# A change to a kernel

A Trainium2 kernel in raw Bass. Each change is traced through the code before it is run; then its result is given, and at the end why.

## The inputs

From the reference program:

~~~python
D_MODEL = 1024
BATCH = 1
SEQ = 512
DEPTH = 1
CHUNK = 64
Q_BLOCK = 128
PLE_DIM = 256
EPS = 1e-6
NEG_INF = -1e30
MLA_HEADS = 8
MLA_Q_RANK = 256
MLA_KV_RANK = 128
MLA_NOPE = 64
MLA_ROPE = 32
MLA_QK = MLA_NOPE + MLA_ROPE
MLA_V = 64
ROPE_THETA = 10000.0
DIFF_HEADS = 4
DIFF_QK = 64
DIFF_V = 2 * DIFF_QK
MIX_WIDTH = MLA_HEADS * MLA_V + DIFF_HEADS * DIFF_V
NUM_BUCKETS = 32
MAX_DISTANCE = 1024
D_FF = 2816
CONV_WIDTH = 3
OFF_Q_LAT = 0
OFF_KV_LAT = OFF_Q_LAT + MLA_Q_RANK
OFF_K_ROPE = OFF_KV_LAT + MLA_KV_RANK
OFF_DIFF_Q = OFF_K_ROPE + MLA_ROPE
OFF_DIFF_K = OFF_DIFF_Q + DIFF_HEADS * 2 * DIFF_QK
OFF_DIFF_V = OFF_DIFF_K + DIFF_HEADS * 2 * DIFF_QK
IN_COLS = OFF_DIFF_V + DIFF_HEADS * DIFF_V
ATT_HEADS = 8
ATT_HEAD_DIM = 128
KV_LATENT = 256
IDX_HEADS = 8
IDX_DIM = 64
TOPK_MAX = 256
ATT_SCALE = ATT_HEAD_DIM ** -0.5
INDEX_SCALE = (IDX_HEADS ** -0.5) * (IDX_DIM ** -0.5)
DN_HEADS = 8
DN_DK = 128
DN_DV = 128
CONV_WIDTH_2 = 4
N_GROUPS = 4
EXPERT_TOPK = 2
def setup_inputs(seed=0):
    out = dict(first_inputs(seed))
    for name, value in second_inputs(seed + 1).items():
        if name != "x":
            out[name + "_2"] = value
    return out
def setup_inputs(seed=0):
    import zlib
    import numpy as np
    out = dict(_drawn_inputs(seed))
    spreads = {}
    factors = {'q_lat_norm_g': 4.518,
     'kv_lat_norm_g': 3.022,
     'mla_q_norm_g': 3.865,
     'mla_k_norm_g': 3.995,
     'lambda_q2': 7.09,
     'conv_b': 4.727,
     'ple_norm_g': 2.765,
     'b_ada_2': 3.912,
     'kv_norm_g_2': 22.82,
     'dn_norm_g_2': 22.091}
    for name, (base, spread) in spreads.items():
        noise = np.random.default_rng([zlib.crc32(name.encode()), seed]).standard_normal(out[name].shape)
        drawn = base * np.exp(spread * noise) if base else spread * noise
        out[name] = jnp.asarray(drawn.astype(out[name].dtype))
    for name, factor in factors.items():
        out[name] = (out[name] * factor).astype(out[name].dtype)
    return out
~~~

## The kernel

This version passes the check below. Parts that the changes do not touch are left out, as marked.

~~~python
import math
from collections import Counter
from contextlib import ExitStack
import numpy as np
import concourse.bass as bass
from concourse import mybir
ALU = mybir.AluOpType
ACT = mybir.ActivationFunctionType
AX = mybir.AxisListType
F32 = mybir.dt.float32
I32 = mybir.dt.int32
P = 128
SEQ, D = 512, 1024
NT, KD = SEQ // P, D // P
EPS, LN_EPS, NEG = 1e-6, 1e-5, -1e30
# ... lines 16 to 19 left out
LAT = Q_RANK + KV_RANK + ROPE
CHUNK, BUCKETS, MAX_DISTANCE = 64, 32, 1024
# ... lines 22 to 24 left out
LAM_INIT = 0.8 - 0.6 * math.exp(0.0)
# ... lines 26 to 30 left out
EXPERTS, EFF = 32, 512
# ... lines 32 to 59 left out
CONSTS, N_CONST = layout([
# ... lines 61 to 65 left out
COLS, N_COLS = layout([
    ("attn_norm_g", KD), ("ffn_norm_g", KD), ("ple_norm_g", KD), ("q_lat_norm_g", 2),
    ("kv_lat_norm_g", 1), ("kv_norm_g_2", 2), ("c_2", KD), ("conv_b", FT), ("b_ada_2", 48),
    ("conv_w", CONV1 * FT), ("conv_w_2", CONV2 * 24)])
ROWS, N_ROWS = layout([
    ("mla_q_norm_g", QK), ("mla_k_norm_g", QK), ("diff_q_norm_g", 64), ("diff_k_norm_g", 64),
    ("diff_out_norm_g", 128), ("dn_norm_g_2", 128), ("a_log_2", 8), ("dt_bias_2", 8),
    ("lambda_q1", 64), ("lambda_k1", 64), ("lambda_q2", 64), ("lambda_k2", 64)])
def shape_constants():
# ... lines 75 to 105 left out
    half, exact = BUCKETS // 2, BUCKETS // 4
# ... lines 107 to 110 left out
    one_hot = (bucket[None, :] == np.arange(BUCKETS)[:, None]).astype(np.float32)
    return c, one_hot
def build(nc, t, out):
    SC1 = [nc.dram_tensor("relative_bias_lines", (P, DIFF_H, 640), F32, kind="Internal").ap(),
           nc.dram_tensor("x_rows", (SEQ, D), F32, kind="Internal").ap(),
           nc.dram_tensor("expert_rows", (2 * SEQ, D), F32, kind="Internal").ap()]
    bias_line, x_rows, y_rows = SC1
    with ExitStack() as ctx:
        def sem(name):
            return ctx.enter_context(nc.semaphore(name))
# ... lines 121 to 136 left out
        cst = keep(N_CONST)
        col = keep(384)
        row = keep(N_ROWS)
        gate_rows = keep(2, D)
# ... lines 141 to 143 left out
        x = keep(NT, D)
        work = top[0]
        def const(name, *dims):
            a, n = CONSTS[name]
            v = cst[:, a:a + n]
            return v.rearrange("p (a b) -> p a b", a=dims[0]) if dims else v
        def column(name, k=None):
            a, n = COLS[name]
            return col[:, a:a + n] if k is None else col[:, a + k:a + k + 1]
        def rows(name):
            a, n = ROWS[name]
            return row[:, a:a + n]
# ... lines 156 to 162 left out
        stat = tiny(8)
# ... lines 164 to 166 left out
        lam = tiny(4)
# ... lines 168 to 179 left out
        SLOT, SLOTS = 4096, 3
# ... lines 181 to 190 left out
        S1 = areas([("lat", (NT, LAT)), ("dq", (NT, 512)), ("dk", (NT, 512)), ("dv", (NT, 512)),
                    ("kT", (MLA_H, SEQ)), ("v", (NT, 512)), ("yT", (KD, SEQ)),
# ... lines 193 to 197 left out
        rope_t = S1["s"][:, 0, :].rearrange("p (a b c) -> p a b c", a=4, b=8)
        xn = S1["pT"].rearrange("p a b c -> p (a b c)")[:, 0:2 * D].rearrange("p (a b) -> p a b", a=2)
        bias_t = None
        diff_bias = S1["kT"].rearrange("p a b -> p (a b)")[:, 0:4 * 512].rearrange("p (a b) -> p a b", a=4)
        diff_o = S1["v"]
        diff_s = [S1["s"][:, j, :] for j in range(4)] + [S1["lat"].rearrange("p a b -> p (a b)")[:, j * SEQ:(j + 1) * SEQ]
                                                        for j in range(2)]
        staging = place(ring + SLOTS * SLOT, 3, P)
# ... lines 206 to 208 left out
        flat_s = S1["s"].rearrange("p a b -> p (a b)")
        one_hot, rel_table = flat_s[:, 512:1152], flat_s[:, 1152:1156]
        rel_wide = flat_s[:, 1156:1668].rearrange("p (a b) -> p a b", a=4)
        bias_head = S1["yT"].rearrange("p a b -> p (a b)")[:, 0:4 * 640].rearrange("p (a b) -> p a b", a=4)
        S2 = areas([("act", (FT, SEQ)), ("conv", (2, SEQ)),
                    ("sig", (2, SEQ)), ("tmp", (SEQ,)), ("p", (NT, PLE)), ("pleT", (2, SEQ)), ("xn", (2, D))])
        S3 = areas([("qT", (8, SEQ)), ("q_idx", (4, SEQ)), ("k_idx", (SEQ,)), ("small", (NT, 344)),
                    ("kvT", (2, SEQ)), ("kT", (8, SEQ)), ("v", (NT, D)), ("sel", (3, SEQ)),
                    ("score", (SEQ,)), ("s", (3, SEQ)), ("pT", (1, NT, SEQ))])
        S4 = areas([("yT", (8, SEQ)), ("dnT", (8, SEQ)), ("q", (HG, SEQ)), ("k", (HG, SEQ)), ("v", (HG, SEQ)),
# ... lines 219 to 223 left out
        S5 = areas([("yT", (8, SEQ)), ("dnT", (8, SEQ)), ("sig", (4, SEQ)), ("mg", (8, SEQ)), ("tmp", (SEQ,))])
        PLACES, SPARE_AT = 10, (0, 3, 6, 7, 8, 9)
        PLACE_AT = [work - NT * D if i is None else work + i * SLOT for i in (8, 4, 5, 2, 0, None, 6, 7, 3, 1)]
# ... lines 227 to 234 left out
        def down_at(i):
            return place(PLACE_AT[i], EFF // P, D)
        xg = moe(D)
# ... lines 238 to 240 left out
        yb = place(CONSTS["chunk_mask"][0], 2, D)
        ln1_rows, ln1_junk = yb, xg
        y_of = place(PLACE_AT[1], 2 * NT, D)
        ln_rows, tail_y = place(PLACE_AT[4], 2, D), place(PLACE_AT[4] + 2 * D, D)
# ... lines 245 to 260 left out
        w_route = place(M0 + 3 * D, KD, 36)
        flat_T = xgT.rearrange("p a b c -> p (a b c)")
        ge = flat_T[:, 0:2 * NT * (BLOCKS + 1)].rearrange("p (a b) -> p a b", a=2 * NT)
        in_block = flat_T[:, 512:512 + 2 * NT * BLOCKS].rearrange("p (a b) -> p a b", a=2 * NT)
        both_and_none = flat_T[:, 768:768 + (NT + 1) * 32].rearrange("p (a b) -> p a b", a=NT + 1)
        both = both_and_none[:, 0:NT, :]
        wide = flat_T[:, 928:928 + NT * 32].rearrange("p (a b) -> p a b", a=NT)
        picked = flat_T[:, 1152:1152 + 2 * NT * 32].rearrange("p (j a b) -> p j a b", j=2, a=NT)
        over_by = flat_T[:, 1408:1408 + EXPERTS * NT].rearrange("p (a b) -> p a b", a=EXPERTS)
        selected = flat_T[:, 1536:1536 + NT * 32].rearrange("p (a b) -> p a b", a=NT)
        slot_past = flat_T[:, 1088:1088 + BLOCKS]
        slot_hot = xg.rearrange("p (a b) -> p a b", a=2 * NT)
        pairs_of = place(M0 + 3 * D, EXPERTS, EXPERTS)
        assert BLOCKS == EXPERTS
        ints = ctx.enter_context(nc.sbuf_tensor("ints", [P, 3 * BLOCKS + SPARE + 1], I32))
        slot_token = ints[:, 0:BLOCKS]
        order_i = ints[:, BLOCKS:2 * BLOCKS + SPARE]
        slot_to = ints[:, 2 * BLOCKS + SPARE:3 * BLOCKS + SPARE]
        spare_i = ints[:, 3 * BLOCKS + SPARE:3 * BLOCKS + SPARE + 1]
        banks = [ctx.enter_context(nc.psum_tensor(f"bank{i}", [P, 512], F32)) for i in range(8)]
# ... lines 281 to 286 stand in the diff
        ln2_loaded = sem("ln_rows_2_loaded")
        route_loaded = sem("route_weights_loaded")
        w_full = [sem(f"weights_in_slot{i}") for i in range(SLOTS)]
        w_free = sem("weights_used_early")
        dve_step, act_step, pool_step = sem("dve_step"), sem("act_step"), sem("pool_step")
        var_ready, std_ready = sem("variance_ready"), sem("deviation_ready")
        tp_ready = sem("rows_to_transpose_ready")
        s_ready, e_ready, p_ready = sem("scores_masked"), sem("scores_exp"), sem("probabilities_ready")
        silu_in, silu_out = sem("conv_ready"), sem("silu_ready")
        sig_out, sig_used = sem("gates_ready"), sem("gates_used")
        to_act, from_act = sem("dve_to_act"), sem("act_to_dve")
        to_pe = sem("dve_to_pe")
        to_pool, from_pool = sem("dve_to_pool"), sem("pool_to_pe")
        line_out, bias_in = sem("bias_line_written"), sem("bias_loaded")
        x_spilled = sem("x_rows_written")
        expand_loaded = sem("expansion_weights_loaded")
        items = []
        def w3(ap):
            return ap.rearrange("(k p) n -> p k n", p=P)
        def item(name, *loads):
            items.append((name, loads))
        def slot_view(n, k, width, extra=0):
            return place(ring + (n % SLOTS) * SLOT + extra, k, width)
        def add(name, src, k, width):
            n = len(items)
            item(name, (slot_view(n, k, width), w3(src)))
# ... lines 313 to 328 left out
        add("ple_proj", W["w_ple_proj"], 2, D)
# ... lines 330 to 350 left out
        for c in range(2):
            for name, src in (("gate_a", wi2[:, OFF_GATE + c * 512:OFF_GATE + (c + 1) * 512]),
                              ("br_a", W["w_br_att_2"][:, c * 512:(c + 1) * 512]),
                              ("gate_d", wi2[:, OFF_GATE + D + c * 512:OFF_GATE + D + (c + 1) * 512]),
                              ("br_d", W["w_br_dn_2"][:, c * 512:(c + 1) * 512])):
                add(name, src, KD, 512)
# ... lines 357 to 359 left out
        for n, (_, loads) in enumerate(items):
            slot_total[n % SLOTS] += 16 * len(loads)
            slot_need.append(slot_total[n % SLOTS])
# ... lines 363 to 384 left out
        for i, u in enumerate(moe_loads[:n_main]):
            if not free_places:
                free_places.append(place_of_load[load_of[next(released)]])
            at_ = free_places.pop(0)
            load_after.append(holds[at_])
            place_of_load.append(at_)
            holds[at_] = i
        for i in range(n_main, len(moe_loads)):
            at_ = SPARE_AT[(i - n_main) % len(SPARE_AT)]
            load_after.append(holds[at_])
            place_of_load.append(at_)
# ... lines 396 to 398 left out
        turn_of_load = [place_of_load[:i + 1].count(at_) for i, at_ in enumerate(place_of_load)]
        xt_full, xt_taken, x_scaled = sem("x_turned"), sem("x_turned_taken"), sem("x_scaled")
        x_gathered = sem("x_gathered")
        x_back, x_grown = sem("x_rows_read_back"), sem("x_rows_times_alpha")
        mod_written, mod_back = sem("modulation_written"), sem("modulation_by_row")
        place_full = [sem(f"expert_weights_in_place{i}") for i in range(PLACES)]
        gate_full, up_full, silu_done, hb_ready = (sem(n) for n in ("gate_full", "up_full", "silu_done", "hidden"))
        ht_full, ht_taken, y_full = sem("hidden_turned"), sem("hidden_turned_taken"), sem("y_full")
        y0_taken, y1_taken = sem("y_left_taken"), sem("y_right_taken")
        y_stored = [sem(f"y_stored{i}") for i in range(2)]
        y_back = [sem(f"y_gathered{q}") for q in range(NT)]
        x_done, out_stored = sem("x_done"), sem("out_stored")
        tables_ready, experts_known = sem("tables_ready"), sem("experts_known")
        slots_known = sem("slots_known")
        def flat(v):
            return v.rearrange("p a b -> p (a b)")
        def inner_at(v, n):
            return v.to_broadcast([P, v.shape[1], n])
        flat_y = S1["yT"].rearrange("p a b -> p (a b)")
        wq = flat_y[:, 0:1536].rearrange("p (a b) -> p a b", a=2)
# ... lines 419 to 426 stand in the diff
            src = src.rearrange("a b n -> (a b n)") if len(src.shape) == 3 else src.rearrange("a n -> (a n)")
            src = src.rearrange("(r p) -> r p", p=P)
# ... lines 429 to 441 stand in the diff
        def _(pe):
            done = Counter()
            nxt = Counter()
            def bank(ring_name):
                n = done[ring_name]
                free = dve_free if ring_name == "dve" else act_free
                if n >= 4:
                    pe.wait_ge(free, n - 3)
                return banks[n % 4 + (0 if ring_name == "dve" else 4)]
            def full(last, ring_name):
                done[ring_name] += 1
                last.then_inc(dve_full if ring_name == "dve" else act_full, 1)
            def taken(ring_name):
                pe.wait_ge(dve_free if ring_name == "dve" else act_free, done[ring_name])
            def weights(name):
                n = nxt["item"]
                assert items[n][0] == name, (items[n][0], name)
                pe.wait_ge(w_full[n % SLOTS], slot_need[n])
                nxt["item"] += 1
                return [v for v, _ in items[n][1]]
            def used(ring_name=None):
                item_done.append((dve_full, done["dve"]) if ring_name == "dve" else (act_full, done["act"]))
# ... lines 464 to 473 left out
                    full(product(b[:, 0:width], [(lhs[:, k, q * P:(q + 1) * P], w[:, k, at:at + width])
                                                 for k in range(kk)]), ring_name)
            def by_feature(ring_name, w, rhs, tiles, kk=KD):
                for m in range(tiles):
                    b = bank(ring_name)
                    full(product(b[:, :], [(w[:, k, m * P:(m + 1) * P], rhs[:, k, :]) for k in range(kk)]),
                         ring_name)
            def turn(ring_name, sources, width=P):
                b = bank(ring_name)
                for i, s in enumerate(sources):
                    last = pe.transpose(b[0:width, i * P:(i + 1) * P], s, ident)
                full(last, ring_name)
            def turn_x(from_xn):
                for q in range(NT):
                    if from_xn:
                        to_wait(tp_ready)
                        src = xnb[:, q % 2, :]
                    else:
                        src = x[:, q, :]
# ... lines 493 to 504 stand in the diff
                        b = bank("dve")
                        full(pe.matmul(b[:, 0:n], rel_wide[0:BUCKETS, h, :], one_hot[0:BUCKETS, a:a + n],
                                       start=True, stop=True), "dve")
                to_wait(to_pe)
            def modulation_sums(c):
                w = weights("ada")[0]
                b = bank("act")
                for k in range(KD):
                    i = 32 * (k % 4)
                    last = pe.matmul(b[i:i + 32, :], cond_b[:, k, :], w[:, k, :], start=(k < 4), stop=(k >= 4))
                full(last, "act")
                used("act")
                mark["ada", c] = done["act"]
            def modulation(c):
                pe.wait_ge(act_free, mark["ada", c])
                b = bank("dve")
                part = ada_part[:, c % 2, :]
                if c in (4, 5, 10, 11):
                    last = pe.matmul(b[:, :], first_of_32.to_broadcast([P, P]), part, start=True, stop=True)
                else:
# ... lines 525 to 528 left out
            xnb = xn
# ... lines 530 to 535 left out
            for q in range(NT):
                if q == 0:
                    to_wait(to_pe)
                turn("dve", [S1["lat"][:, q, k * P:(k + 1) * P] for k in range(3)])
            taken("dve")
            pe.wait_ge(expand_loaded, 32)
            def head_turns(G, width):
                to_wait(tp_ready)
                u = nxt["unit"]
                nxt["unit"] += 1
                src = heads[:, u % 2, 0:G * width].rearrange("p (g d) -> p g d", g=G)
                per = 4
                for a in range(0, G, per):
                    turn("act", [src[:, a + i, :] for i in range(per)], width)
# ... lines 550 to 570 left out
            def attention(name, qT, kT, K, v_of, out_of, pT):
# ... lines 572 to 577 left out
                def turns(n):
                    h, q = units[n]
                    to_wait(p_ready)
                    src = sbuf[:, n % 3, :]
                    turn("act", [src[:, k * P:(k + 1) * P] for k in range(q + 1)])
# ... lines 583 to 592 left out
                sbuf = (S1 if name == "mla" else S3)["s"]
# ... lines 594 to 608 left out
            attention("mla", hT, S1["kT"], QK,
                      lambda k, h: S1["v"][:, k, h * 64:(h + 1) * 64],
                      lambda b, h: b[64 * (h % 2):64 * (h % 2) + 64, :], S1["pT"])
            for q in range(NT):
                head_turns2 = head_turns
                for _ in range(2):
                    to_wait(tp_ready)
# ... lines 616 to 633 left out
            def diff_values(n):
# ... lines 635 to 637 left out
                full(product(b[:, 0:P], [(S1["pT"][:, n % 2, k, 0:P], S1["dv"][:, k, h * P:(h + 1) * P])
# ... lines 639 to 649 left out
            for q in range(NT):
                to_wait(tp_ready)
                turn("act", [diff_o[:, q, h * P:(h + 1) * P] for h in range(4)])
            taken("act")
            for c in range(2):
                by_token("dve", weights("out")[0], S1["yT"], 512)
                used("dve")
            mark["attention added"] = done["dve"]
            xnb = S2["xn"]
# ... lines 659 to 664 left out
            for c in range(2):
                open_banks = []
                for i, (k0, nk) in enumerate(down_parts):
                    w = weights("down")[0]
                    for q in range(NT):
                        if i == 0:
                            n = done["dve"] + q
                            pe.wait_ge(dve_free, n - 3)
                            open_banks.append(banks[n % 4])
# ... lines 674 to 679 left out
                    if i < 2:
                        last.then_inc(w_free, 1)
                        nxt["wfree"] += 1
                        item_done.append((w_free, nxt["wfree"]))
# ... lines 684 to 691 left out
            item_done.append(None)
# ... lines 693 to 752 left out
            for g in range(2):
                for part in range(3):
                    w = weights("qkv")[0]
                    for i in range(4):
# ... lines 757 to 760 left out
                        if part:
                            to_wait(to_pe)
                            b = bank("act")
                            full(product(b[:, :], [(const("ones"), flat(S4[("tmp", "decay")[i % 2]]))]), "act")
# ... lines 765 to 775 left out
                def result_turn(g):
                    to_wait(tp_ready)
                    turn("act", [result[:, h, :] for h in range(HG)])
                pe.wait_ge(silu_out, FT + 12 * (g + 1))
                for ch in range(NT):
# ... lines 781 to 792 left out
                    for lv in range(6):
                        to_wait(from_pool)
                        turned_at = []
                        for half in HALVES:
# ... lines 797 to 800 left out
                            turned_at.append(done["act"])
# ... lines 802 to 829 left out
            for c in range(2):
                by_feature("act", weights("gate_a")[0], hT, 4)
                used("act")
                by_feature("dve", weights("br_a")[0], S5["yT"], 4)
# ... lines 834 to 877 left out
            pe.matmul(b[:, 0:(NT + 1) * 32], const("upper_strict"), flat(both_and_none), start=True, stop=False)
# ... lines 879 to 896 left out
            def weights_here(n, kind, view):
                out_ = []
                for m in members(SEQUENCE[n]):
                    i = load_of[n, kind, m]
                    pe.wait_ge(place_full[place_of_load[i]], 16 * turn_of_load[i])
                    out_.append(view(place_of_load[i]))
# ... lines 903 to 941 left out
        def _(dve):
            n_of = Counter()
            def V(ins, signal=None):
                signal = dve_step if signal is None else signal
                ins.then_inc(signal, 1)
                n_of[signal] += 1
                dve.wait_ge(signal, n_of[signal])
            def take():
                n = n_of["taken"]
                n_of["taken"] += 1
                dve.wait_ge(dve_full, n + 1)
                return banks[n % 4]
# ... lines 954 to 956 left out
            tt, ts, stt = dve.tensor_tensor, dve.tensor_scalar, dve.scalar_tensor_tensor
# ... lines 958 to 961 left out
            def invert(s):
                wait_next(std_ready)
                V(dve.reciprocal(s, s))
            def scale_var(s, width, eps, signal=None):
                V(ts(s, s, 1.0 / width, eps, ALU.mult, ALU.add), signal)
            def norm_heads(dst, src, G, width, gain, sq, signal=None):
                sq = sq[:, 0:G * width].rearrange("p (g d) -> p g d", g=G)
                V(tt(sq, src, src, ALU.mult))
                V(dve.tensor_reduce(stat8[:, 0:G], sq, AX.X, ALU.add))
                scale_var(stat8[:, 0:G], width, EPS, var_ready)
                invert(stat8[:, 0:G])
                V(tt(dst, src, inner(stat8[:, 0:G], width), ALU.mult))
                V(tt(dst, dst, over(gain, G), ALU.mult), signal)
            def turned_in(q, gain, shift=None):
                for hf in range(2):
                    b = take()
                    o = hT[:, 4 * hf:4 * hf + 4, q * P:(q + 1) * P]
                    b4 = b[:, :].rearrange("p (a b) -> p a b", a=4)
                    if shift is None:
                        V(tt(o, b4, inner(gain[:, 4 * hf:4 * hf + 4], P), ALU.mult), dve_free)
                    else:
                        V(tt(o, b4, inner(gain[:, 4 * hf:4 * hf + 4], P), ALU.mult))
                        V(tt(o, o, inner(shift[:, 4 * hf:4 * hf + 4], P), ALU.add), dve_free)
            def norm_x(buf, sq, gain):
                for q in range(NT):
                    V(dve.tensor_tensor_reduce(sq, x[:, q, :], x[:, q, :], 1.0, 0.0, ALU.mult, ALU.add,
                                               stat[:, q:q + 1]))
                scale_var(stat[:, 0:NT], D, EPS, var_ready)
                invert(stat[:, 0:NT])
                for q in range(NT + 1):
                    if q < NT:
# ... lines 993 to 1007 stand in the diff
                    o = gate_rows[:, c // 10, (c % 2) * 512:(c % 2) * 512 + 512]
                    V(stt(o, b[:, :], 1.0, o, ALU.add, ALU.add), dve_free)
                else:
# ... lines 1011 to 1018 stand in the diff
                for a, n in ((0, 512), (512, 128)):
                    V(dve.tensor_copy(bias_head[:, h, a:a + n], take()[:, 0:n]), dve_free)
            wait_next(from_act)
            V(dve.tensor_reduce(first_of_32, ident.rearrange("p (a b) -> p b a", b=32)[:, 0, :], AX.X, ALU.add))
            V(dve.tensor_copy(cond_b, inner(cond, 32)), to_pe)
            V(ts(a_neg, a_neg, -1.0, None, ALU.mult))
            V(tt(lam[:, 2:3], lam[:, 0:1], lam[:, 1:2], ALU.subtract))
            V(ts(lam[:, 2:3], lam[:, 2:3], LAM_INIT, None, ALU.add))
            lat = S1["lat"]
            dve.wait_ge(act_free, 4)
            for a, w, o in ((0, Q_RANK, 0), (Q_RANK, KV_RANK, 4)):
                sq = square[:, 0:NT * w].rearrange("p (g d) -> p g d", g=NT)
                V(tt(sq, lat[:, :, a:a + w], lat[:, :, a:a + w], ALU.mult))
                V(dve.tensor_reduce(stat8[:, o:o + 4], sq, AX.X, ALU.add))
                scale_var(stat8[:, o:o + 4], w, EPS, var_ready if o else None)
            invert(stat8[:, 0:8])
            V(tt(lat[:, :, 0:Q_RANK], lat[:, :, 0:Q_RANK], inner(stat8[:, 0:4], Q_RANK), ALU.mult))
            V(tt(lat[:, :, Q_RANK:384], lat[:, :, Q_RANK:384], inner(stat8[:, 4:8], KV_RANK), ALU.mult), to_pe)
            a = COLS["q_lat_norm_g"][0]
            for q in range(NT):
                b = take()
                V(tt(latT[:, :, q * P:(q + 1) * P], b[:, 0:384].rearrange("p (a b) -> p a b", a=3),
                     inner(col[:, a:a + 3], P), ALU.mult), dve_free)
# ... lines 1042 to 1055 left out
            for q in range(NT):
# ... lines 1057 to 1062 left out
                norm_heads(v, v, 8, QK, rows("mla_q_norm_g"), square)
                rope(v, q, tp_ready)
                heads_free(u + 1)
                v = heads[:, 1, :].rearrange("p (g d) -> p g d", g=8)
                for a in range(2):
                    b4 = take()[:, :].rearrange("p (a b) -> p a b", a=4)
                    V(dve.tensor_copy(v[:, 4 * a:4 * a + 4, 0:64], b4[:, :, 0:64]))
                    V(dve.tensor_copy(S1["v"][:, q, 256 * a:256 * a + 256].rearrange("p (a b) -> p a b", a=4),
# ... lines 1071 to 1075 left out
                norm_heads(v, v, 8, QK, rows("mla_k_norm_g"), square)
                rope(v, q, tp_ready)
            modulation(2 * NT - 1)
            def attention(name, s, scale, bias_of, put):
# ... lines 1080 to 1087 left out
                def share(n):
# ... lines 1089 to 1092 left out
                    V(ts(s[:, n % 3, 0:w], s[:, n % 3, 0:w], r, None, ALU.mult), p_ready)
# ... lines 1094 to 1105 left out
            def put_mla(b, h):
                o = slice(64 * (h % 2), 64 * (h % 2) + 64)
                V(dve.tensor_copy(S1["yT"][o, h // 2, :], b[o, :]), dve_free)
            attention("mla", S1["s"], QK ** -0.5, lambda q: const("chunk_mask")[:, 384 - q * P:512], put_mla)
            for q in range(NT):
                for j, (src, g) in enumerate(((S1["dq"], "diff_q_norm_g"), (S1["dk"], "diff_k_norm_g"))):
                    u = 8 + 2 * q + j
                    heads_free(u)
                    norm_heads(heads[:, j, 0:512].rearrange("p (g d) -> p g d", g=8),
                               src[:, q, :].rearrange("p (g d) -> p g d", g=8), 8, 64, rows(g), square, tp_ready)
            dve.wait_ge(bias_in, 16 * DIFF_H)
            V(tt(diff_bias, diff_bias, over(const("chunk_mask"), DIFF_H), ALU.add))
            s = S1["s"]
# ... lines 1119 to 1133 left out
            for n, (h, q) in enumerate(diff_units):
# ... lines 1135 to 1140 left out
                V(ts(s1, s1, row_sum[:, j + 1:j + 2], lam[:, 2:3], ALU.mult, ALU.mult))
# ... lines 1142 to 1145 left out
            for q in range(NT):
                v = diff_o[:, q, :].rearrange("p (g d) -> p g d", g=4)
                norm_heads(v, v, 4, P, rows("diff_out_norm_g"), square, tp_ready)
# ... lines 1149 to 1154 left out
            norm_x(S2["xn"], flat(S2["conv"]), column("ffn_norm_g"))
            def conv(b, dst, taps_, w_col, bias, signal):
                if bias is None:
                    V(ts(dst, b[:, :], w_col(taps_ - 1), None, ALU.mult))
                else:
                    V(ts(dst, b[:, :], w_col(taps_ - 1), bias, ALU.mult, ALU.add))
                for back in range(1, taps_):
                    o = dst[:, back:SEQ]
# ... lines 1163 to 1165 left out
            for a, n in ff_chunks:
                ms = range(a // P, (a + n) // P)
                for m in ms:
                    if m >= 2:
                        dve.wait_ge(silu_out, m - 1)
                    conv(take(), S2["conv"][:, m % 2, :], CONV1,
                         lambda j: column("conv_w", j * FT + m), column("conv_b", m), silu_in)
# ... lines 1173 to 1176 left out
            norm_x(S2["xn"], flat(S2["conv"]), column("ple_norm_g"))
# ... lines 1178 to 1188 left out
            for q in range(NT):
                turned_in(q, mod[:, 1, :], mod[:, 0, :])
# ... lines 1191 to 1195 left out
            V(dve.tensor_reduce(stat[:, 0:NT], sq, AX.X, ALU.add))
            scale_var(stat[:, 0:NT], KV_LAT, EPS, var_ready)
            invert(stat[:, 0:NT])
            V(tt(sm[:, :, 0:256], sm[:, :, 0:256], inner(stat[:, 0:NT], 256), ALU.mult))
            V(ts(w_idx, sm[:, :, 320:328], (IDX_H ** -0.5) * (IDX_D ** -0.5), None, ALU.mult))
            u, au = sm[:, :, 256:264], sm[:, :, 264:272]
            V(tt(u, sm[:, :, 328:336], over(rows("dt_bias_2"), NT), ALU.add))
            V(ts(au, u, -1.0, None, ALU.mult))
            V(tt(au, au, u, ALU.max), to_act)
# ... lines 1205 to 1208 left out
            V(ts(eg, gsum, 1.0, None, ALU.mult), to_act)
            wait_next(from_act)
            V(tt(beg, beta, eg, ALU.mult))
            for q in range(NT):
                b = take()
                V(tt(S3["kvT"][:, :, q * P:(q + 1) * P], b[:, 0:256].rearrange("p (a b) -> p a b", a=2),
                     inner(column("kv_norm_g_2"), P), ALU.mult), dve_free)
            for q in (1, 2, 3):
                w = (q + 1) * P
                sc, tm = S3["score"][:, 0:w], S3["s"][:, 0, 0:w]
                for h in range(IDX_H):
                    V(ts(sc if h == 0 else tm, take()[:, 0:w], 0.0, w_idx[:, q, h:h + 1], ALU.max, ALU.mult),
# ... lines 1221 to 1227 left out
                V(ts(S3["sel"][:, q - 1, 0:w], sc, BIG / 2, NEG, ALU.is_gt, ALU.mult))
# ... lines 1229 to 1234 left out
            for g in range(2):
                gh = slice(g * HG, g * HG + HG)
                def result_norm(g, ch, step):
                    if step == 0:
                        V(tt(result_sq, result, result, ALU.mult))
                    if step == 1:
                        V(dve.tensor_reduce(stat8[:, 0:HG], result_sq, AX.X, ALU.add))
                        scale_var(stat8[:, 0:HG], P, EPS, var_ready)
                    if step == 2:
                        invert(stat8[:, 0:HG])
                    if step == 3:
                        V(tt(result, result, inner(stat8[:, 0:HG], P), ALU.mult))
                    if step == 4:
                        V(tt(result, result, over(rows("dn_norm_g_2"), HG), ALU.mult))
                    if step == 5:
                        V(tt(result, result, B["z"][:, ch, :].rearrange("p (a b) -> p a b", a=HG), ALU.mult),
                          tp_ready)
                for part, name in enumerate("qkv"):
                    for i in range(4):
                        if part:
                            before = B["qkv"[part - 1]][:, i, :]
                            dve.wait_ge(silu_out, FT + 12 * g + 4 * (part - 1) + i + 1)
                            sq = flat(B[("tmp", "decay")[i % 2]])
                            V(tt(sq, before, before, ALU.mult), to_pe)
                        m = part * 8 + g * 4 + i
                        conv(take(), B[name][:, i, :], CONV2,
                             lambda j: column("conv_w_2", j * 24 + m), None, silu_in)
# ... lines 1262 to 1271 left out
                def decays_bound(ch):
                    V(tt(tail, g_last[ch % 2], gsum[:, ch, gh], ALU.subtract))
                    V(ts(B["decay"], B["decay"], 0.0, None, ALU.min), to_act)
# ... lines 1275 to 1339 left out
            def normalised(q, g, b, signal):
                invert(stat[:, 4 + q:5 + q])
                V(ts(x[:, q, :], x[:, q, :], stat[:, q:q + 1], stat[:, 4 + q:5 + q], ALU.add, ALU.mult))
# ... lines 1343 to 1345 left out
            def out2_added(q):
                for c in range(2):
                    o = x[:, q, c * 512:(c + 1) * 512]
                    V(tt(S5["tmp"], take()[:, :], gate_rows[:, 0, c * 512:(c + 1) * 512], ALU.mult), dve_free)
                    V(stt(o, o, ALPHA, S5["tmp"], ALU.mult, ALU.add), var_ready if c else None)
# ... lines 1351 to 1354 left out
            V(ts(rev, const("iota")[:, 0:8], -1.0, 16.0, ALU.mult, ALU.add))
            for j in range(2):
                V(ts(token_key[:, j * NT:(j + 1) * NT], const("token"), float(j * SEQ - EMPTY), None, ALU.add))
# ... lines 1358 to 1361 left out
            turned_in(0, mod[:, 3, :], mod[:, 2, :])
            ln1(1)
            out2_added(2)
            turned_in(1, mod[:, 3, :], mod[:, 2, :])
# ... lines 1366 to 1368 left out
            turned_in(2, mod[:, 3, :], mod[:, 2, :])
# ... lines 1370 to 1372 left out
            turned_in(3, mod[:, 3, :], mod[:, 2, :])
# ... lines 1374 to 1393 left out
            V(dve.tensor_copy(flat(rank_all), take()[:, 0:(NT + 1) * 32]), dve_free)
# ... lines 1395 to 1397 left out
            V(ts(past, place_of, float(SINGLES), float(HALF), ALU.min, ALU.mult))
            V(stt(row_of, place_of, float(HALF), past, ALU.mult, ALU.add))
            V(ts(past, place_of, float(SINGLES), -float(HALF), ALU.is_ge, ALU.mult))
            V(ts(past, past, float(P), None, ALU.add))
# ... lines 1402 to 1424 left out
            V(ts(slot_past, b, float(SEQ - EMPTY), -float(SEQ), ALU.is_ge, ALU.mult))
            V(stt(slot_token, b, float(EMPTY), slot_past, ALU.add, ALU.add), slots_known)
            V(ts(slot_to, b, float(EMPTY), None, ALU.add), dve_free)
# ... lines 1428 to 1431 left out
            V(ts(order_i, order_f, float(EXPERTS - 1), None, ALU.min), experts_known)
            V(dve.tensor_copy(spare_i, spare_end[:, EXPERTS - 1:EXPERTS]), tables_ready)
            V(tt(e_tmp[:, :, 0:4], logit[:, :, 0:4], inner(r_g, 4), ALU.subtract), to_act)
            V(tt(r_m2, r_m2, r_m1, ALU.subtract), to_act)
            def gates():
# ... lines 1437 to 1440 left out
                V(ts(r_m1, r_m2, 1.0, None, ALU.add))
# ... lines 1442 to 1475 left out
            for q in range(NT):
# ... lines 1477 to 1479 left out
                V(stt(x[:, q, :], y_of[:, 2 * q + 1, :], gate_of[1][:, q:q + 1], tail_y, ALU.mult, ALU.add), var_ready)
# ... lines 1481 to 1484 left out
        def _(act):
# ... lines 1486 to 1488 left out
                ins.then_inc(signal, 1)
                n_of[signal] += 1
                act.wait_ge(signal, n_of[signal])
            def take():
                n = n_of["taken"]
                n_of["taken"] += 1
                act.wait_ge(act_full, n + 1)
                return banks[4 + n % 4]
            def wait_next(s, n=1):
                n_of["w", s] += n
                act.wait_ge(s, n_of["w", s])
            def root(s):
                wait_next(var_ready)
                C(act.activation(s, s, ACT.Sqrt), std_ready)
            def spread_of(q, junk):
                wait_next(var_ready)
                mean, dev = stat[:, q:q + 1], stat[:, 4 + q:5 + q]
                C(act.activation(junk, x[:, q, :], ACT.Copy, scale=-1.0 / D, accum_out=mean))
                C(act.activation(junk, x[:, q, :], ACT.Square, bias=mean, accum_out=dev))
# ... lines 1508 to 1520 stand in the diff
            root(stat8[:, 0:8])
            def modulation_part(c):
                copy_out(ada_part[:, c % 2, :], take()[:, :])
            for q in range(NT):
                for j, dst in enumerate((hT, S1["kT"])):
                    modulation_part(2 * q + j)
                    root(stat8[:, 0:8])
                    for a in range(2):
                        copy_out(dst[0:QK, 4 * a:4 * a + 4, q * P:(q + 1) * P],
                                 take()[0:QK, :].rearrange("p (a b) -> p a b", a=4))
            def attention(name, s, pT):
                nbuf = pT.shape[1]
                def exp(n):
                    w = (units[n][1] + 1) * P
                    wait_next(s_ready)
                    v = s[:, n % 3, 0:w]
                    C(act.activation(v, v, ACT.Exp, bias=neg_max[:, n % 4:n % 4 + 1], scale=-1.0,
                                     accum_out=row_sum[:, n % 4:n % 4 + 1]), e_ready)
                def turned(n):
# ... lines 1540 to 1552 left out
            attention("mla", S1["s"], S1["pT"])
            for q in range(NT):
                for j in range(2):
                    root(stat8[:, 0:8])
                    copy_out(hT[:, 4 * j:4 * j + 4, q * P:(q + 1) * P],
                             take()[:, :].rearrange("p (a b) -> p a b", a=4))
            for n in range(len(diff_units) + 1):
# ... lines 1560 to 1567 left out
                if n >= 1:
# ... lines 1569 to 1571 left out
                    copy_out(S1["pT"][:, (n - 1) % 2, 0:q + 1, 0:P],
                             take()[:, 0:(q + 1) * P].rearrange("p (a b) -> p a b", a=q + 1))
            for q in range(NT):
                root(stat8[:, 0:4])
                copy_out(S1["yT"][:, 4:8, q * P:(q + 1) * P], take()[:, :].rearrange("p (a b) -> p a b", a=4))
            root(stat[:, 0:NT])
# ... lines 1578 to 1580 left out
            root(stat[:, 0:NT])
# ... lines 1582 to 1589 left out
            root(stat[:, 0:NT])
            wait_next(to_act)
# ... lines 1592 to 1596 left out
            wait_next(to_act)
# ... lines 1598 to 1607 left out
            for g in range(2):
                for part, name in enumerate("qkv"):
                    for i in range(4):
                        if part:
                            C(act.activation(flat(B[("tmp", "decay")[i % 2]]), take()[:, :], ACT.Sqrt,
# ... lines 1613 to 1618 left out
                def four_out(dst):
                    copy_out(dst, take()[:, :].rearrange("p (a b) -> p a b", a=HG))
                def result_out(ch):
                    four_out(B["dnT"][:, g * HG:(g + 1) * HG, ch * P:(ch + 1) * P])
                def decays(ch):
                    wait_next(to_act)
# ... lines 1625 to 1628 left out
                for ch in range(NT):
                    four_out(B["AT"])
                    for lv in range(6):
# ... lines 1632 to 1637 left out
                        if lv == 1 and ch:
                            root(stat8[:, 0:HG])
# ... lines 1640 to 1645 left out
                root(stat8[:, 0:HG])
# ... lines 1647 to 1657 left out
            wait_next(to_act)
            C(act.activation(e_tmp[:, :, 0:4], e_tmp[:, :, 0:4], ACT.Exp), from_act)
            wait_next(to_act)
# ... lines 1661 to 1680 left out
        def _(pool):
# ... lines 1682 to 1686 left out
            for h in range(DIFF_H):
                src = bass.AP(tensor=bias_line.tensor, offset=h * 640 + 127,
                              ap=[[DIFF_H * 640 - 1, P], [1, 512]])
                pool.dma_start(diff_bias[:, h, :], src).then_inc(bias_in, 16)
# ... lines 1691 to 1705 left out
            for j, name in enumerate(("ln_g_2", "ln_b_2")):
                src = bass.AP(tensor=t[name].tensor, offset=0, ap=[[0, P], [1, D]])
                pool.dma_start(ln1_rows[:, j, :], src).then_inc(ln_loaded, 16)
# ... lines 1709 to 1729 left out
            gather(0)
            gather(1)
            for n in range(MAIN):
                if n + 2 < MAIN:
                    gather(n + 2)
                scatter(n)
            pool.wait_ge(tables_ready, 1)
            with pool.If(spare_blocks(pool) > 0):
                gather(MAIN)
                gather(MAIN + 1)
                for n in range(MAIN, BLOCKS):
                    if n + 2 < BLOCKS:
                        gather(n + 2)
                    scatter(n)
                for s in range(2):
                    pool.wait_ge(y_stored[s], 16 * (BLOCKS // 2))
            for s in range(2):
                pool.wait_ge(y_stored[s], 16 * ((MAIN + 1 - s) // 2))
            for q in range(NT):
                pool.dma_start(y_of[:, 2 * q:2 * q + 2, :],
# ... lines 1750 to 1758 stand in the diff
                    sp.dma_start(wq, w3(W["w_uq"])).then_inc(expand_loaded, 16)
                    sp.dma_start(wkv, w3(W["w_ukv"])).then_inc(expand_loaded, 16)
                if n >= SLOTS:
                    sp.wait_ge(*item_done[n - SLOTS])
                for dst, src in loads:
                    sp.dma_start(dst, src).then_inc(w_full[n % SLOTS], 16)
            place_free = [(dve_full, mark["branch", 0]), (dve_full, mark["branch", 2]), (dve_full, mark["branch", 3]),
                          item_done[len(items) - 3], item_done[len(items) - 2], (x_spilled, 16 * NT),
                          (to_pe, mark["x normalised"]), (to_pe, mark["x normalised"]), (dve_full, mark["routed"]),
                          item_done[len(items) - 1]]
            def load(i):
                at_ = place_of_load[i]
                if load_after[i] is None:
                    sp.wait_ge(*place_free[at_])
                    if PLACE_AT[at_] == work - NT * D:
                        sp.wait_ge(dve_full, mark["routed"])
                else:
                    n_, kind_, _ = moe_loads[load_after[i]]
                    used_ = {"gate": (gate_full, n_ + 1), "up": (up_full, n_ + 1), "down": (y_full, 2 * n_ + 2)}[kind_]
                    sp.wait_ge(*used_)
                _, kind, m = moe_loads[i]
                w = t[{"gate": "w_gate_2", "up": "w_up_2", "down": "w_down_2"}[kind]][0]
                if m < FIXED:
                    src = w[m:m + 1, :, :]
                else:
                    sp.wait_ge(experts_known, 1)
                    src = w[bass.ds(sp.value_load(order_i[0:1, m:m + 1], min_val=0, max_val=EXPERTS - 1), 1), :, :]
                dst = down_at(at_) if kind == "down" else wide_at(at_)
                sp.dma_start(dst, src.rearrange("e (p k) n -> p (e k) n", p=P)).then_inc(place_full[at_], 16)
            for i in range(n_main):
                load(i)
            sp.wait_ge(y_full, 2 * (MAIN - 1))
            sp.dma_start(x, x_rows.rearrange("(q p) n -> p q n", p=P)).then_inc(x_back, 16)
            for j, name in enumerate(("ln_g_2", "ln_b_2")):
                src = bass.AP(tensor=t[name].tensor, offset=D, ap=[[0, P], [1, D]])
                sp.dma_start(ln_rows[:, j, :], src).then_inc(ln2_loaded, 16)
            sp.wait_ge(tables_ready, 1)
            with sp.If(spare_blocks(sp) > 0):
                for i in range(n_main, len(moe_loads)):
                    load(i)
            for q in range(NT):
                sp.wait_ge(x_done, q + 1)
                sp.dma_start(out[0, q * P:(q + 1) * P, :], x[:, q, :]).then_inc(out_stored, 16)
            sp.wait_ge(out_stored, 16 * NT)
_CONST_NAMES = ("shape_constants", "distance_buckets")
_NAMES = [
    "x", "p", "attn_norm_g", "w_in", "q_lat_norm_g", "w_uq", "kv_lat_norm_g", "w_ukv", "mla_q_norm_g",
    "mla_k_norm_g", "diff_q_norm_g", "diff_k_norm_g", "lambda_q1", "lambda_k1", "lambda_q2", "lambda_k2",
    "diff_out_norm_g", "rel_bias", "w_out", "ffn_norm_g", "w_gate", "w_up", "conv_w", "conv_b", "w_down",
# ... lines 1808 to 1810 left out
def program(nc, inputs):
    arrays, t = {}, {}
    consts = dict(zip(_CONST_NAMES, shape_constants()))
# ... lines 1814 to 1817 left out
    out = nc.dram_tensor("out", (1, SEQ, D), F32, kind="ExternalOutput").ap()
# ... lines 1819 to 1827 left out
~~~

## The check

Each version is built for the chip and then run in the instruction-level simulator with its race detector on. The run must end, and the outputs must be finite and agree with the reference within bounds. A version can fail by a data race, a semaphore race, a deadlock, NaN or inf, wrong values, a read of memory that it has not written, or a refusal by the build. The simulator fills memory that was never written with NaN and refuses most reads of bytes that still belong to an earlier tile. The race detector takes semaphore waits and drains, with what follows from them, as order. Queue order serves between TensorE's matmuls and transposes, except in the row-tile case below; on another engine it does not order a compute instruction's write after an earlier compute instruction's read, whatever the distance. It also counts as data races, when nothing orders them, two engines on one PSUM bank and 32-partition quadrant, reads included; two matmuls from different row tiles of one tiling mode into one bank and quadrant; and two Pool instructions in which different Q7 cores both read or both write the same 16 partitions, the cores being counted from each operand's start partition. A wait on an engine's compute instruction covers its earlier compute instructions. Most reads of SBUF or PSUM bytes last written under another tensor's name are refused, padding included.

## Change 1, to the kernel above

~~~diff
--- before.py
+++ after.py
@@ -281,6 +281,7 @@
         dve_full, dve_free = sem("dve_ring_full"), sem("dve_ring_free")
         act_full, act_free = sem("act_ring_full"), sem("act_ring_free")
         loaded = sem("inputs_loaded")
+        constants_loaded, columns_loaded = sem("constants_loaded"), sem("columns_loaded")
         x_loaded = sem("x_loaded")
         p_loaded = sem("p_loaded")
         ln_loaded = sem("ln_rows_loaded")
@@ -419,8 +420,8 @@
         wkv = flat_y[:, 1536:2560].rearrange("p (a b) -> p a b", a=1)
         def spread(name, n, offset=0):
             return bass.AP(tensor=t[name].tensor, offset=offset, ap=[[0, P], [1, n]])
-        first_loads = [(cst, t["shape_constants"]), (one_hot[0:BUCKETS, :], t["distance_buckets"]),
-                       (rel_table[0:BUCKETS, :], t["rel_bias"])]
+        column_loads = []
+        first_loads = [(one_hot[0:BUCKETS, :], t["distance_buckets"]), (rel_table[0:BUCKETS, :], t["rel_bias"])]
         for name, (a, n) in COLS.items():
             k = 0
             src = t[name]
@@ -429,13 +430,14 @@
             while k < n:
                 g, r = divmod(a + k, P)
                 m = min(n - k, P - r)
-                first_loads.append((staging[r:r + m, g, :], src[k:k + m, :]))
+                column_loads.append((staging[r:r + m, g, :], src[k:k + m, :]))
                 k += m
         for name, (a, n) in ROWS.items():
             first_loads.append((rows(name), spread(name, n)))
         for j in range(2):
             first_loads.append((gate_rows[:, j, :], spread("b_ada_2", D, (2 + 3 * j) * D)))
         n_loads = len(first_loads)
+        n_columns = len(column_loads)
         one_hot_free = S1["s"][:, 0, 0:64]
         block = ctx.enter_context(nc.Block())
         @block.tensor
@@ -493,12 +495,14 @@
                     for hf in range(2):
                         turn("dve", [src[:, (4 * hf + k) * P:(4 * hf + k + 1) * P] for k in range(4)])
                 taken("dve")
-            pe.wait_ge(loaded, 16 * n_loads)
+            pe.wait_ge(constants_loaded, 16)
+            pe.wait_ge(columns_loaded, 16 * n_columns)
             for g in range(3):
                 n = min(P, N_COLS - g * P)
                 b = bank("dve")
                 full(pe.transpose(b[:, 0:n], staging[0:n, g, :], ident[0:n, 0:n]), "dve")
             def biases():
+                pe.wait_ge(loaded, 16 * n_loads)
                 to_wait(to_pe)
                 for h in range(DIFF_H):
                     for a, n in ((0, 512), (512, 128)):
@@ -993,15 +997,7 @@
                         V(ts(buf[:, q % 2, :], x[:, q, :], stat[:, q:q + 1], None, ALU.mult), tp_ready)
                     if q >= 1:
                         turned_in(q - 1, gain)
-            dve.wait_ge(loaded, 16 * n_loads)
             V(dve.memset(eps_col, EPS))
-            for j in range(2):
-                V(dve.tensor_tensor_reduce(one_hot_free, rows(f"lambda_q{j + 1}"), rows(f"lambda_k{j + 1}"),
-                                           1.0, 0.0, ALU.mult, ALU.add, lam[:, j:j + 1]))
-            V(ts(rows("diff_out_norm_g"), rows("diff_out_norm_g"), 1.0 - LAM_INIT, None, ALU.mult), to_act)
-            for g in range(3):
-                n = min(P, N_COLS - g * P)
-                V(dve.tensor_copy(col[:, g * P:g * P + n], take()[:, 0:n]), dve_free)
             def modulation(c):
                 b = take()
                 if c in (4, 5, 10, 11):
@@ -1011,8 +1007,25 @@
                     j = {0: 0, 1: 1, 3: 2, 4: 3}[c // 2]
                     V(stt(mod[:, j, (c % 2) * 4:(c % 2) * 4 + 4], b[:, 0:4], float(j % 2),
                           column("b_ada_2")[:, 4 * c:4 * c + 4], ALU.add, ALU.add), dve_free)
-            dve.wait_ge(x_loaded, 16)
-            norm_x(xn, flat(S1["yT"])[:, 3 * D:4 * D], column("attn_norm_g"))
+            for q in range(NT):
+                dve.wait_ge(x_loaded, 16 * (q + 1))
+                V(dve.tensor_tensor_reduce(flat(S1["yT"])[:, 3 * D:4 * D], x[:, q, :], x[:, q, :], 1.0, 0.0,
+                                           ALU.mult, ALU.add, stat[:, q:q + 1]))
+            scale_var(stat[:, 0:NT], D, EPS, var_ready)
+            for g in range(3):
+                n = min(P, N_COLS - g * P)
+                V(dve.tensor_copy(col[:, g * P:g * P + n], take()[:, 0:n]), dve_free)
+            invert(stat[:, 0:NT])
+            for q in range(NT + 1):
+                if q < NT:
+                    V(ts(xn[:, q % 2, :], x[:, q, :], stat[:, q:q + 1], None, ALU.mult), tp_ready)
+                if q >= 1:
+                    turned_in(q - 1, column("attn_norm_g"))
+            dve.wait_ge(loaded, 16 * n_loads)
+            for j in range(2):
+                V(dve.tensor_tensor_reduce(one_hot_free, rows(f"lambda_q{j + 1}"), rows(f"lambda_k{j + 1}"),
+                                           1.0, 0.0, ALU.mult, ALU.add, lam[:, j:j + 1]))
+            V(ts(rows("diff_out_norm_g"), rows("diff_out_norm_g"), 1.0 - LAM_INIT, None, ALU.mult), to_act)
             V(dve.tensor_copy(rel_wide[0:BUCKETS, :, :],
                               rel_table[0:BUCKETS, :, None].to_broadcast([BUCKETS, DIFF_H, P])), to_pe)
             for h in range(DIFF_H):
@@ -1508,13 +1521,15 @@
                 C(act.activation(dev, dev, ACT.Sqrt, bias=ln_eps_col, scale=1.0 / D), std_ready)
             def copy_out(dst, src):
                 C(act.activation(dst, src, ACT.Copy), act_free)
+            for dst, src in first_loads:
+                act.dma_start(dst, src).then_inc(loaded, 16)
+            root(stat[:, 0:NT])
+            act.wait_ge(dve_free, 3)
             act.wait_ge(loaded, 16 * n_loads)
             wait_next(to_act)
             C(act.activation(lam[:, 0:2], lam[:, 0:2], ACT.Exp))
             C(act.activation(a_neg, rows("a_log_2"), ACT.Exp))
-            act.wait_ge(dve_free, 3)
             C(act.activation(cond, column("c_2"), ACT.Silu), from_act)
-            root(stat[:, 0:NT])
             for name, w in (("lat", LAT), ("dq", 512), ("dk", 512), ("dv", 512)):
                 for q in range(NT):
                     copy_out(S1[name][:, q, :], take()[:, 0:w])
@@ -1750,9 +1765,11 @@
                                y_rows.rearrange("(j q p) n -> q p j n", j=2, p=P)[q]).then_inc(y_back[q], 16)
         @block.sync
         def _(sp):
-            for dst, src in first_loads:
-                sp.dma_start(dst, src).then_inc(loaded, 16)
-            sp.dma_start(x, t["x"][0].rearrange("(q p) n -> p q n", p=P)).then_inc(x_loaded, 16)
+            for q in range(NT):
+                sp.dma_start(x[:, q, :], t["x"][0, q * P:(q + 1) * P, :]).then_inc(x_loaded, 16)
+            sp.dma_start(cst, t["shape_constants"]).then_inc(constants_loaded, 16)
+            for dst, src in column_loads:
+                sp.dma_start(dst, src).then_inc(columns_loaded, 16)
             for n, (_, loads) in enumerate(items):
                 if n == 4:
                     sp.wait_ge(line_out, 16)
~~~

### Trace

1. The hunks in order.
 - Semaphores: `constants_loaded` and `columns_loaded` are added.
 - Load lists: `cst` leaves `first_loads`, and the `staging` pieces move to `column_loads`. `n_columns` counts them.
 - TensorE: the `loaded` wait becomes `constants_loaded` at 16 and `columns_loaded` at `16 * n_columns`. `biases()` gains the `loaded` wait.
 - VectorE: the leading `loaded` wait goes, and the lambda sums, the `diff_out_norm_g` scaling and the `col` copies move. `norm_x` for the first norm is written out inline, with a wait on `x_loaded` at `16 * (q + 1)` per tile. The `col` copies sit between `scale_var` and `invert`; the `loaded` wait and the lambda work follow the norm.
 - ScalarE: it issues `first_loads`, runs `root(stat[:, 0:NT])` first, then waits for `dve_free` 3, `loaded` and `to_act`.
 - Sync: four DMAs of `x[:, q, :]` on `x_loaded`, then `cst`, then `column_loads`.

2. The transposes of the columns. Sync writes `cst` with `constants_loaded` += 16 and the pieces of `staging` with `columns_loaded` += 16 each. `N_COLS` is 24 + 2 + 1 + 2 + 8 + 22 + 48 + 66 + 96 = 269, taking `FT` as 22 and the convolution widths as 3 and 4. Group widths are then 128, 128 and 13, so `staging[0:n, g, :]` is covered by the pieces. Is either count ambiguous? `constants_loaded` has one DMA. `columns_loaded` is awaited only at the full total, which needs every increment. Both waits stand before the first read of `ident` or `staging`, so the move closes.

3. The moved `col` copies and the VectorE ring. TensorE still issues three column transposes first, into banks 0, 1 and 2, and VectorE's first three `take()` calls are the `col` copies, waiting for `dve_full` 1, 2 and 3. The takes in `turned_in` come next and the bias takes after those. The copies still raise `dve_free` to 3, which is what `act.wait_ge(dve_free, 3)` needs before `column("c_2")` is read. The first `turned_in(0, column("attn_norm_g"))` follows the copies on VectorE, and each `V` waits for its own completion. The lines where TensorE calls `turn_x` and `biases` are left out, but the order of VectorE takes (columns, norm, biases) is the old one.

4. Could the new order deadlock? VectorE raises `var_ready` after the four sums. ScalarE's `root` needs only that and raises `std_ready`. VectorE's column takes need TensorE, which needs only Sync's DMAs. `invert` then finds `std_ready`. Norm tiles 0 and 1 use `xn` slots 0 and 1; at q = 2, slot 0 is rewritten only after `turned_in(0, ...)` has consumed both TensorE banks made from it, except that `turned_in(0)` runs in the q = 1 trip, before the q = 2 write. The order is therefore the old one. ScalarE waits for `to_act`, which VectorE raises after the norm and the `loaded` wait; ScalarE issued those loads before any wait. VectorE's `wait_next(from_act)` comes after the bias copies, and ScalarE's `from_act` does not depend on those copies. No cycle appears in the printed lines.

5. Reads of the row inputs. `one_hot`, `rel_table`, `rows(...)` and `gate_rows` are written by the DMAs in `first_loads`. VectorE reads `rel_table`, `rows(...)` and `gate_rows` after `dve.wait_ge(loaded, 16 * n_loads)`. ScalarE reads `rows("a_log_2")` after its own wait, and TensorE reads `one_hot` after the wait in `biases`. All use the full total of 2 + 12 + 2 = 16 DMAs, 256. The lambda scratch `one_hot_free` is `flat_s[:, 0:64]`, below `one_hot` at 512, so no overlap arises. VectorE's later read of `ident` has no direct wait on `constants_loaded`, but it follows takes of transposes that TensorE issued after that wait, so it is ordered.

6. Scratch for the squares: `flat(S1["yT"])[:, 3 * D:4 * D]` covers 3072 to 4096. `wq` and `wkv` end at 2560, as does `bias_head`, so it is clear of them. Bytes read from `x` are written by the x DMAs only; ScalarE's DMAs are plain loads on an HWDGE queue, which is legal.

7. The x loads. Sync issues, with no wait between them, `sp.dma_start(x[:, q, :], t["x"][0, q * P:(q + 1) * P, :]).then_inc(x_loaded, 16)` for q = 0 to 3. VectorE runs `dve.wait_ge(x_loaded, 16 * (q + 1))` and then reads `x[:, q, :]`. The thresholds are 16, 32, 48 and 64. Does 16 mean that tile 0 has landed?

8. Each DMA spans 128 partitions. The Trainium skill, in "DMA: Bandwidth & Descriptors", says such a transfer uses 16 SDMA engines, each posting +1 as its own share lands, and that completion is not FIFO per issuing engine. With DMAs 0 and 1 in flight, ten engines may have finished both shares while six have finished none: the semaphore reads 20, the wait for 16 passes, and six engines' partitions of tile 0 are not there. The same page names exactly this: two DMAs in flight on one semaphore let the later one's early completions fill the count. At q = 1 the threshold 32 can be met with shares from DMAs 2 and 3; at q = 2, 48 can be met with shares from DMA 3. Only q = 3, at 64, is the full total.

9. Does anything else order those reads? Nothing precedes the q = 0 trip on VectorE except `V(dve.memset(eps_col, EPS))`, and Sync waits for nothing between the four starts. The former code had one DMA and one wait at 16, which was unambiguous. The new waits at 16, 32 and 48 can each be met by different sets of increments, and the reads of x tiles 0 to 2 have no other order behind their loads.

10. Weighing. The ring order, the count totals and the ScalarE/VectorE handshakes close. The fault is the shared `x_loaded` with intermediate thresholds, met at the first VectorE access of `x`. It is a property of the program, whichever engine finishes first. It also leaves a possible stale or unwritten read, but the ambiguous wait comes before that read. The forecast is a semaphore race on `x_loaded`.

Verdict before the run: it fails with a semaphore race (chance of passing: 6 in 100).

### Result

The version failed with a semaphore race.

~~~text
SemaphoreRace: DVE (I-6883) waits for semaphore $107 x_loaded >= 16, which can be met by SP (I-14368) (incremented it to 16) and also by SP (I-14371) (incremented it to 64): on hardware the wait may pass after either.
~~~

## Trying a fix

Steps 7 to 9 found it: VectorE (DVE) waits for `x_loaded` >= 16 for tile 0, while Sync's (SP) first x DMA raises it to 16 and the unordered fourth to 64. Thresholds 32 and 48 share the slip. Each tile needs its own semaphore, awaited at 16.

~~~diff
--- before.py
+++ after.py
@@ -283,5 +283,5 @@
         loaded = sem("inputs_loaded")
         constants_loaded, columns_loaded = sem("constants_loaded"), sem("columns_loaded")
-        x_loaded = sem("x_loaded")
+        x_loaded = [sem(f"x_loaded{q}") for q in range(NT)]
         p_loaded = sem("p_loaded")
         ln_loaded = sem("ln_rows_loaded")
@@ -1009,5 +1009,5 @@
                           column("b_ada_2")[:, 4 * c:4 * c + 4], ALU.add, ALU.add), dve_free)
             for q in range(NT):
-                dve.wait_ge(x_loaded, 16 * (q + 1))
+                dve.wait_ge(x_loaded[q], 16)
                 V(dve.tensor_tensor_reduce(flat(S1["yT"])[:, 3 * D:4 * D], x[:, q, :], x[:, q, :], 1.0, 0.0,
                                            ALU.mult, ALU.add, stat[:, q:q + 1]))
@@ -1767,5 +1767,5 @@
         def _(sp):
             for q in range(NT):
-                sp.dma_start(x[:, q, :], t["x"][0, q * P:(q + 1) * P, :]).then_inc(x_loaded, 16)
+                sp.dma_start(x[:, q, :], t["x"][0, q * P:(q + 1) * P, :]).then_inc(x_loaded[q], 16)
             sp.dma_start(cst, t["shape_constants"]).then_inc(constants_loaded, 16)
             for dst, src in column_loads:
~~~

Each of the four semaphores now has one DMA and one wait at its full 16, so no other tile can satisfy it, and the per-tile start of the norm stays. Three semaphores are added; message number 107 suggests room below 256. A left-out use of `x_loaded` would break on the list, and a second fault could lie behind the first, but the other new waits take full totals. A pass is likely. Chance of passing: 85 in 100.

The patched version passed the check.

The run confirms that one semaphore per tile, awaited at its full 16, closes the race; the patched version was not run on a chip. The patch cures the fault and gives up nothing: the four loads and the per-tile waits stay. It adds three semaphores. No left-out use of `x_loaded`, which the forecast allowed for, broke the build. The other new waits stand at full totals, so no other place needs mending.

## Why change 1 failed

The deciding rule is the one that step 8 takes from the DMA page of the Trainium skill: a partial total of a semaphore shared by DMAs in flight together does not show that a given one has landed. Before the change, one DMA loaded all of `x` and one wait took its full 16.

A chip can be harmed: that page reports stale partitions seen on trn2 from this pattern, gone once each in-flight buffer got its own semaphore. Here VectorE could sum squares of rows of `x` that have not landed. This kernel was not run on a chip.

The trace in hindsight. The right cause was reached before the run; step 8 decided it and step 9 found no other order. The patched version passed with just that cause mended.

Step 5's count stands: `ROWS` prints 12 names, so `first_loads` holds 16 DMAs and `loaded` reaches 256.

Step 2's sum of 269 takes `FT` as 22 and the convolution widths as 3 and 4, whose defining lines are left out; 2816 / 128 and the reference constants support them. Steps 3 and 4 rest partly on left-out calls of `turn_x` and `biases`.

To carry over. When several DMAs are in flight together, as when one load is split, check that no wait for one of them uses a partial total of a semaphore that they share; give each piece that is awaited separately its own semaphore.
